# A change to a kernel

A Trainium2 kernel in raw Bass. Each change is traced through the code before it is run; then its result is given, and at the end why.

## The inputs

From the reference program:

~~~python
D_MODEL = 2048
BATCH = 1
SEQ = 256
DEPTH = 1
HEAD_DIM = 128
GRID_W = 64
Q_BLOCK = 128
EPS = 1e-6
A_HEADS = D_MODEL // (2 * HEAD_DIM)
A_KV_HEADS = A_HEADS // 4
A_GROUP = A_HEADS // A_KV_HEADS
A_ROPE_THETA = 10000.0
AXIAL_DIM = HEAD_DIM // 2
B_VDIM = 2 * HEAD_DIM
B_HEADS = D_MODEL // (2 * B_VDIM)
PARTIAL_ROPE_DIM = HEAD_DIM // 4
PARTIAL_ROPE_THETA = 500000.0
A_Q = A_HEADS * HEAD_DIM
A_KV = A_KV_HEADS * HEAD_DIM
B_QK = B_HEADS * 2 * HEAD_DIM
B_V = B_HEADS * B_VDIM
D_IN = A_Q + 2 * A_KV + 2 * B_QK + B_V
D_MIX = A_Q + B_V
D_FF = 5632
DEPTH_2 = 2
CTX_LEN = 256
POOL_WIDTH = D_MODEL // 4
CONV_WIDTH = D_MODEL // 4
NA_WIDTH = D_MODEL - POOL_WIDTH - CONV_WIDTH
MIX_WIDTH = POOL_WIDTH + NA_WIDTH + CONV_WIDTH
POOL_WINDOWS = (2, 4, 8, 16)
POOL_GROUP = POOL_WIDTH // len(POOL_WINDOWS)
NA_HEAD_DIM = 64
NA_HEADS = NA_WIDTH // NA_HEAD_DIM
NA_KH = 8
NA_KW = 16
ROPE_THETA = 10000.0
CONV_K = 31
NORM_EPS = 1e-6
LN_EPS = 1e-5
OFF_A_V = 0
def setup_inputs(seed=0):
    out = dict(first_inputs(seed))
    for name, value in second_inputs(seed + 1).items():
        if name != "x":
            out[name + "_2"] = value
    return out
def setup_inputs(seed=0):
    import zlib
    import numpy as np
    out = dict(_drawn_inputs(seed))
    spreads = {}
    factors = {'ffn1_norm': 5.081,
     'mix_norm': 3.025,
     'a_q_norm': 8.0,
     'a_k_norm': 8.0,
     'b_q_norm': 4.934,
     'b_k_norm': 4.578,
     'b_subln': 5.887,
     'ffn2_norm': 8.0,
     'out_norm': 2.875,
     'ctx_2': 2.794,
     'b_mod_2': 8.0,
     'norm_g_2': 8.0,
     'pool_scale_2': 4.243,
     'na_rpb_2': 24.703,
     'conv_dw_b_2': 57.762,
     'conv_ln_g_2': 42.021,
     'conv_ln_b_2': 64.0,
     'conv_pw_b_2': 60.247,
     'final_norm_g_2': 21.201}
    for name, (base, spread) in spreads.items():
        noise = np.random.default_rng([zlib.crc32(name.encode()), seed]).standard_normal(out[name].shape)
        drawn = base * np.exp(spread * noise) if base else spread * noise
        out[name] = __import__('jax').numpy.asarray(drawn.astype(out[name].dtype))
    for name, factor in factors.items():
        out[name] = (out[name] * factor).astype(out[name].dtype)
    return out
~~~

## The kernel

This version passes the check below. Parts that the changes do not touch are left out, as marked.

~~~python
from contextlib import ExitStack
import numpy as np
import concourse.bass as bass
from concourse import mybir
F32 = mybir.dt.float32
F32R = mybir.dt.float32r
ACT = mybir.ActivationFunctionType
ALU = mybir.AluOpType
AX = mybir.AxisListType.X
P = 128
D = 2048
KT = D // P
L = 256
# ... lines 14 to 18 left out
HD = 128
A_HEADS, B_HEADS = 8, 4
SCALE = HD ** -0.5
LAMBDA_INIT = 0.2
NA_H, NA_D = 16, 64
GRID = 64
RPB_R, RPB_C = 15, 31
# ... lines 26 to 30 left out
LOOK = 2
RING = 4
KH = D // 2
MODS = 96
def rope_tables():
    t = np.arange(L, dtype=np.float32)
    rows, cols = np.floor(t / GRID).astype(np.float32), (t % GRID).astype(np.float32)
# ... lines 38 to 48 left out
def pool_matrices():
    m = np.zeros((len(POOLS), L, L), np.float32)
    for g, w in enumerate(POOLS):
        for t in range(L):
            lo, hi = max(t - w // 2, 0), min(t + (w - w // 2) - 1, L - 1)
# ... lines 54 to 56 left out
def bias_rows(rpb):
    q, k = np.arange(GRID)[:, None], np.arange(GRID)[None, :]
    first = np.clip(q - 8, 0, GRID - 16)
    cols = np.clip(k - q + RPB_C // 2, 0, RPB_C - 1)
    rows = np.arange(6)[None, :] + 5 - np.arange(2)[:, None]
    b = rpb[:, :, rows[:, None, :, None], cols[None, :, None, :]]
# ... lines 63 to 66 left out
        self.pieces, self.taken, self.groups, self.fulls, self.turns = pieces, taken, groups, fulls, turns
def build(nc, a, out, xs_dram):
    ctx = ExitStack()
    with ctx:
        sem_names = """raw0 raw1 raw2 raw3 hi_made lo_made pieces_used acc_done acc_taken tp_done tg_full tg_hi
# ... lines 72 to 81 stand in the diff
        def at(name, offset, shape, dt=F32):
            top[0] = max(top[0], base + offset + 4 * int(np.prod(shape[1:])))
            return nc.alloc_sbuf_tensor_at(name, shape, dt, offset=base + offset)
        K1 = 1024
        raw = at("raw", 0, [P, RING, 2 * CH])
        hi = at("hi", 16 * K1, [P, RING, CH], F32R)
        lo = at("lo", 24 * K1, [P, RING, CH], F32R)
        H = 32 * K1
        Q = 96 * K1
# ... lines 91 to 118 left out
        hT = [at("hT_hi", H, [P, KT, 2 * L], F32R), at("hT_lo", H + 32 * K1, [P, KT, 2 * L], F32R)]
        x4 = at("x4", Q, [P, 4, D])
        tm2 = at("tm2", Q + 32 * K1, [P, 2, CH])
        tm3 = at("tm3", Q + 40 * K1, [P, CH])
        sdg = at("sdg", Q + 100 * K1, [P, 4, P])
# ... lines 124 to 129 stand in the diff
        psc = at("psc", Q + 50 * K1, [P, CH])
        pdT = at("pdT", Q + 52 * K1, [P, 4, 2 * L])
        gatb = at("gatb", Q + 48 * K1, [P, 2, D])
# ... lines 133 to 141 left out
        pr = at("pr", H + 8 * K1, [P, 4, CH])
# ... lines 143 to 157 left out
        ident = keep("ident", [P, P])
# ... lines 159 to 178 left out
        mx = keep("mx", [P, 2, 2])
        nm4 = keep("nm4", [P, 4, 2])
        sm4 = keep("sm4", [P, 4, 2])
        rr4 = keep("rr4", [P, 4, 2])
# ... lines 183 to 191 left out
        acc = [ctx.enter_context(nc.psum_tensor(f"acc{i}", [P, CH], F32)) for i in range(4)]
# ... lines 193 to 195 left out
        phases = {}
        total = [0, 0, 0, 0, 0]
        def phase(name, pieces, taken, groups, fulls=0, turns=None):
            phases[name] = Phase(*total)
            for k, n in enumerate((pieces, taken, groups, fulls, groups if turns is None else turns)):
# ... lines 201 to 210 left out
        phase("at1", 0, 0, B_HEADS)
        phase("o1", 4 * 16, 8, 0)
        phase("n3", 0, 0, 8)
# ... lines 214 to 220 stand in the diff
            phase(f"n4{ly}", 0, 0, 32 if ly else 16, 32 if ly else 16, 0)
            phase(f"ca{ly}", 5 * 16, 5 * NT[ly], 0)
            for nm_, _, n, nt in SEGS[ly]:
                phase(f"s{ly}{nm_}", n * 16, n * nt, 0)
            phase(f"mx{ly}", 0, 0, 16, 0, 8)
# ... lines 226 to 232 left out
        TG = ((1, 0, 0, 0), (1, 1, 2, 1), (0, 0, 8, 0), (2, 0, 4, 1), (2, 1, 6, 0), (3, 0, 18, 1), (3, 1, 20, 0),
# ... lines 234 to 249 left out
        def o_done_at(eng, ph, n, t):
            if t == 0:
                eng.wait_ge(S["acc_done"], ph.done + n + 1)
            else:
                eng.wait_ge(S["pieces_used"], ph.pieces + O_END[n])
# ... lines 255 to 261 left out
        def wait(eng, name, value):
            if not isinstance(value, int) or value > 0:
                eng.wait_ge(S[name], value)
# ... lines 265 to 267 left out
        def kt_of(n):
            u, half = spot(n)
            return 2 * u + half
        def gate_at(nt, c, j):
            at_ = ((0, 8), (0, 9), (1, 3), (1, 4), (1, 7), (1, 8), (2, 3), (2, 4)) if nt == 4 else \
                ((0, 8), (1, 3), (2, 3), (3, 3))
            return [at_.index((c, j))] if (c, j) in at_ else []
        def strip_of(nt, i):
            return (i % 2, i // 2) if nt == 4 else (0, i)
        def o_bank(nt, k):
# ... lines 278 to 287 stand in the diff
        def x_kt(p):
            return p if p < 4 else p // 2 + 2 if p % 2 == 0 and p <= 26 else None
        def pool_places(ly):
# ... lines 291 to 302 left out
        def hi_piece(act, g):
            u, half = spot(g)
            if half == 0:
                act.wait_ge(S[f"raw{u % RING}"], 16 * (u // RING + 1))
            wait(act, "pieces_used", g + 1 - RING)
            act.activation(hi[:, g % RING, :], raw_piece(g), ACT.Copy).then_inc(S["hi_made"], 1)
        def lo_piece(dve, g):
            dve.wait_ge(S["hi_made"], g + 1)
            dve.tensor_tensor(lo[:, g % RING, :], raw_piece(g), hi[:, g % RING, :].bitcast(F32),
                              ALU.subtract).then_inc(S["lo_made"], 1)
# ... lines 313 to 319 left out
        def chunk_pieces(pe, src, nt, p0, kts, bank, free, after=None, before=None, apart=False, between=None):
            def high_product(j, t):
                if j == 0:
                    free(t)
                kt = kt_of(j)
                mm_high(pe, bank[t][:], src(0, kt, t), src(1, kt, t), (p0 + j) % RING, j == 0)
            def low_product(j, t):
                last = mm_low(pe, bank[t][:], src(0, kt_of(j), t), (p0 + j) % RING, j == kts - 1)
                if j == kts - 1 and t < nt - 1:
                    last.then_inc(S["acc_done"], 1)
                if t == nt - 1:
                    last.then_inc(S["pieces_used"], 1)
# ... lines 332 to 364 left out
        def bank_done(eng, ph, nt, c, t, kts=16):
            if t < nt - 1:
                eng.wait_ge(S["acc_done"], ph.done + (nt - 1) * c + t + 1)
            else:
                eng.wait_ge(S["pieces_used"], ph.pieces + kts * (c + 1))
# ... lines 370 to 410 left out
        def mod_load(eng, n):
            wait(eng, "mod_done", n - 1)
            ly, m = divmod(n, MODS)
            cols = slice(m // 2 * P, (m // 2 + 1) * P)
            eng.dma_start(mw[:, n % 2], a["wmt"][ly, cols, m % 2 * KH:(m % 2 + 1) * KH])\
               .then_inc(S[mod_landed(n)[0]], 16)
        block = ctx.enter_context(nc.Block())
        @block.sync
        def _(sp):
# ... lines 420 to 459 left out
            for ly in range(2):
# ... lines 461 to 483 left out
                last = phases[f"mx{ly}"]
# ... lines 485 to 498 left out
        def _(act):
# ... lines 500 to 643 left out
            def at1_side(s):
# ... lines 645 to 659 left out
                for g in now(T_AT, s - 5):
                    act.wait_ge(S["tq_done"], g + 1)
                    c0 = TG[g][2]
# ... lines 663 to 780 left out
            for ly in range(2):
                nt = NT[ly]
                z_side = (ca0_side, ca1_side)[ly]
                def ca_side(c, j, ly=ly, nt=nt, z_side=z_side):
                    z_side(c, j)
                    ph = phases[f"ca{ly}"]
                    if c in (2, 4) and 5 <= j < 5 + nt:
                        act.wait_ge(S["acc_taken"], ph.taken + c * nt)
                        t = j - 5
                        if c == 2:
                            act.activation(ca[:, 1, t], ca[:, 1, t], ACT.Sigmoid).then_inc(S["sig_made"], 1)
                        else:
                            act.activation(ca[:, 4, t], ca[:, 4, t], ACT.Silu).then_inc(S["ag_made"], 1)
                    if c == 3 and j in (2, 3, 8, 9):
                        k = (2, 3, 8, 9).index(j)
                        if k == 0:
                            act.wait_ge(S["pad_made"], 2 * (ly + 1))
                        act.wait_ge(S["yt_done"], 4 * ly + k + 1)
                        act.activation(yT[:, k, 0:nt // 2, PAD:PAD + L],
                                       tp[k % 2][:, 0:nt * P].rearrange("p (s n) -> p s n", n=L),
                                       ACT.Copy).then_inc(S["yt_taken"], 1)
                    if (c, j) in pool_places(ly)[1]:
                        g = pool_places(ly)[1].index((c, j))
                        act.wait_ge(S["pl_done"], 4 * ly + g + 1)
                        act.activation(pdT[:, g, 0:nt * P], cg[g % 2][:, 0:nt * P], ACT.Copy).then_inc(S["pl_taken"], 1)
                for n in range(LOOK):
                    z_side(0, n)
                stream(phases[f"ca{ly}"].pieces, 5, after=ca_side)
                def gate_c(c, j, ly=ly, nt=nt):
# ... lines 810 to 821 stand in the diff
                    k = (4 if ly else 0) + t
                    act.wait_ge(S["cz_done"], k + 1)
                    if t >= 2:
                        act.wait_ge(S["pw_done"], k - 1)
                    for c in range(4):
                        ins = act.activation(sT[:, t % 2, c * P:(c + 1) * P], cg[t % 2][:, c * P:(c + 1) * P], ACT.Silu,
# ... lines 828 to 830 left out
                def take_k(p):
                    act.wait_ge(S["cg_done"], cgs + 2 * p + 2)
                    act.activation(Tk[p % 2][:], cg[1][:], ACT.Copy).then_inc(S["cg_taken"], 1)
                def na_exp(u):
                    s = u % 4
                    act.wait_ge(S["m_ready"], 16 + u0 + u + 1)
                    if kinds[u % U][1] < 2:
                        act.activation(pr[:, s], pr[:, s], ACT.Exp, bias=nm4[:, s, 0:1], scale=-1.0,
                                       accum_out=sm4[:, s, 0:1]).then_inc(S["p_made"], 1)
                    else:
                        for t in range(2):
                            cols = slice(t * L, (t + 1) * L)
                            ins = act.activation(pr[:, s, cols], pr[:, s, cols], ACT.Exp, bias=nm4[:, s, t:t + 1], scale=-1.0,
                                                 accum_out=sm4[:, s, t:t + 1])
                        ins.then_inc(S["p_made"], 1)
                def na_pt(u):
                    act.wait_ge(S["pt_done"], u0 + u + 1)
                    act.wait_ge(S["o_done"], 12 + v0 + max(u // 2 - 1, 0))
                    act.activation(pt[:, u % 4], tp[u % 2][:], ACT.Copy).then_inc(S["pt_taken"], 1)
# ... lines 850 to 859 left out
                G = U // 2
# ... lines 861 to 865 left out
                if G == 2:
                    take_k(1)
                na_groups(step, nt)
                units += 8 * U
                cgs += 16
                def o_hi(n, ly=ly, nt=nt):
                    ph, dst = phases[f"mx{ly}"], hT[0][:, kt_of(n), 0:nt * P]
                    if n in O_TURNED:
                        k = O_TURNED.index(n)
                        act.wait_ge(S["tp_done"], ph.turns + k + 1)
# ... lines 876 to 882 stand in the diff
                    for i in gate_at(nt, c, j - 6):
                        who, k = strip_of(nt, i)
                        act.wait_ge(S["gs_done"], 8 * ly + i + 1)
                        act.activation(gatb[:, who, k * CH:(k + 1) * CH], cg[i % 2][:], ACT.Copy).then_inc(S["gs_taken"], 1)
# ... lines 887 to 911 left out
            act.wait_ge(S["rs_made"], norms[0])
            act.wait_ge(S["w_made"], x_w[0] + 8)
            act.activation(x4[:, 0], x4[:, 0], ACT.Copy, scale=zs[:, 0:1]).then_inc(S["y_made"], 1)
            act.wait_ge(S["y_made"], 1)
# ... lines 916 to 918 left out
        def _(dve):
# ... lines 920 to 924 left out
                dve.tensor_tensor(dst, src, dst_hi, ALU.subtract).then_inc(S["tg_lo"], 1)
# ... lines 926 to 965 left out
            def z_full(ph, src, n, streams):
                f0 = ph.fulls + later(streams)
                wait(dve, "tg_lo", ph.groups - ph.fulls + f0 + n - 1)
                cols = slice(streams[0] * L, (streams[-1] + 1) * L)
                dve.tensor_tensor(tm2[:, n % 2, cols], src[:, kt_of(n), cols], cg[int(streams == (1,))][:, cols], ALU.mult)\
                   .then_inc(S["tg_full"], 1)
            def z_lo(ph, n, streams):
                kt = kt_of(n)
                dve.wait_ge(S["tg_hi"], ph.groups + later(streams) + n + 1)
                for who in streams:
                    cols = slice(who * L, (who + 1) * L)
# ... lines 977 to 980 left out
            def mod_part(n):
# ... lines 982 to 986 left out
                dst = modp[:, m % 2, ly * (MODS // 2) + m // 2]
# ... lines 988 to 991 left out
            def gate_up(ph, gates, ly, extra):
                def u_lo(c, f):
                    cols = slice(4 * c + 2 * f, 4 * c + 2 * f + 2)
# ... lines 995 to 1092 left out
            def proj_take(pos, t):
                if t == 0 and 3 <= pos <= 6:
                    dve.wait_ge(S["tq_done"], (2, 5, 7, 9)[pos - 3])
                dst = kav[:, t] if pos == 0 else qkc[:, (pos - 1) % 2, t] if pos < 7 else vd[:, t, (pos - 7) * CH:(pos - 6) * CH]
# ... lines 1097 to 1100 left out
            def axial_tables(k):
                g = gbc[:, k].rearrange("p (b s n) -> p b s n", b=2, s=2)
                dve.tensor_tensor(tA[:, k, 0], ropa[:, 0], both_tiles(gbc[:, k], HD), ALU.mult)
                for t in range(2):
                    dst, sn = (v.rearrange("p (b s n) -> p b s n", b=2, s=2) for v in (tA[:, k, 1, t], ropa[:, 1, t]))
# ... lines 1106 to 1143 left out
            def k_scaled(pos, t):
                nh, c0 = (2, 0) if pos == 0 else (4, 4 * pos - 2)
# ... lines 1146 to 1180 left out
                dve.tensor_copy(ob[:, h], tp[1][:].rearrange("p (t n) -> p t n", n=L)).then_inc(S["o_taken"], 1)
# ... lines 1182 to 1271 left out
                dve.tensor_tensor(xv, acc[2 * (c % 2) + t][:], xv, ALU.add).then_inc(S["acc_taken"], 1)
# ... lines 1273 to 1294 left out
                dve.tensor_tensor(v, v, gain, ALU.mult).then_inc(S["w_made"], 1)
# ... lines 1296 to 1317 left out
                dve.tensor_tensor(cst[:, t], x1[:, t, 3 * CH:D], ogc[:], ALU.mult).then_inc(S["w_made"], 1)
# ... lines 1319 to 1356 left out
                    dve.tensor_tensor(tm3[:], acc[3][:], gatb[:, 1, 3 * CH:D], ALU.mult).then_inc(S["tmp_made"], 1)
                    dve.wait_ge(S["tmp_made"], 16)
                    xv = x4[:, 3, 3 * CH:D]
                    dve.tensor_tensor(xv, tm3[:], xv, ALU.add).then_inc(S["acc_taken"], 1)
# ... lines 1361 to 1375 left out
            for ly in range(2):
# ... lines 1377 to 1380 left out
                    dve.tensor_copy(ca[:, CA[i][1], t], acc[first_bank(nt, i) + t][:]).then_inc(S["acc_taken"], 1)
                z_side = (ca0_side, ca1_side)[ly]
                def ca_side(c, j, ly=ly, nt=nt, z_side=z_side):
# ... lines 1384 to 1387 left out
                        dve.tensor_tensor(ca[:, 0, t], ca[:, 0, t], ca[:, 1, t], ALU.mult).then_inc(S["glu_made"], 1)
# ... lines 1389 to 1392 left out
                    if c == 4 and j in ((9, 10, 14, 15) if ly == 0 else (14, 15)):
# ... lines 1394 to 1397 left out
                        dve.wait_ge(S["ag_made"], 4 * ly + t + 1)
                        link(dve.tensor_tensor(ya[:, t], cg[t % 2][:], psc[:], ALU.mult))
                        dve.tensor_tensor(ya[:, t], ya[:, t], ca[:, 4, t], ALU.mult).then_inc(S["py_taken"], 1)
# ... lines 1401 to 1403 left out
                dve.wait_ge(S["yt_taken"], 4 * ly + 4)
                ns_ = nt // 2
                def rope(c, j, ly=ly):
                    p, r = divmod(16 * c + j - LOOK, 4)
                    xv = qkvg[:, 0:2, 0:2, p * P:(p + 1) * P]
                    if r == 0:
                        dve.wait_ge(S["na_in"], 32 * (ly + 1))
                        wait(dve, "st_dve", 8 * ly + p)
# ... lines 1412 to 1421 left out
                    else:
                        dve.wait_ge(S["rot_made"], 3 * (8 * ly + p + 1))
                        dve.tensor_tensor(xv, rot[:, 0], rot[:, 1], ALU.add).then_inc(S["st_dve"], 1)
                for nm_, c0, n_, snt in SEGS[ly]:
                    def tap(i, s, c0=c0):
                        j = i + c0
                        dve.wait_ge(S["conv_step"], j * 16 + (132 * ly + s + 1))
                        c, kk = s % 4, s // 4
                        yv = yT[:, c, 0:ns_, bass.ds(j * 4 + kk, L)]
# ... lines 1431 to 1436 stand in the diff
                    stream(phases[f"s{ly}{nm_}"], n_, snt, take4, extra=tap, after=rope if nm_ == "v" else None)
                for t in range(nt):
                    dve.wait_ge(S["cf_done"], (4 if ly else 0) + t + 1)
                    link(dve.bn_stats(bn[:, t], acc[t][:]))
# ... lines 1441 to 1444 left out
                dve.wait_ge(S["cf_sd"], ly + 1)
                link(dve.reciprocal(sv[:, 0:nt], sv[:, 0:nt]))
                U = 6 if nt == 4 else 4
                u0, v0, kinds = units, units // 2, kinds_of(nt)
                dve.wait_ge(S["acc_taken"], phases[f"mx{ly}"].taken)
                cg0 = 12 + 16 * ly
                G = U // 2
# ... lines 1452 to 1455 left out
                def na_max(u):
                    s = u % 4
                    e, t = kinds[u % U]
                    dve.wait_ge(S["s_done"], 16 + u0 + u + 1)
# ... lines 1460 to 1462 left out
                    if t < 2:
                        first = (2 * (u // U) + e) * 6 * GRID + (2 - 2 * t) * GRID
                        w = ball[:, first:first + L]
                        both = bass.AP(tensor=w.tensor, offset=w.offset, ap=[w.ap[0], [NA_H * 6 * GRID - first, 2], [1, L]])
                        dve.tensor_tensor_reduce(pr[:, s].rearrange("p (s n) -> p s n", n=L),
                                                 acc[e][:].rearrange("p (s n) -> p s n", n=L), both, -1.0, 3e38, ALU.add,
                                                 ALU.min, nm4[:, s, 0:1]).then_inc(S["m_ready"], 1)
                    else:
                        for k in range(2):
                            cols = slice(k * L, (k + 1) * L)
# ... lines 1473 to 1501 stand in the diff
                        if g + 1 < 8 * G:
                            na_max(u)
                    na_out(g - 1)
                dve.wait_ge(S["gc_made"], 4 * ly + nt)
                def conv_gate(t):
# ... lines 1507 to 1512 left out
                    for k in range(2):
                        cols = slice(k * L, (k + 1) * L)
                        ins = dve.tensor_tensor(r2[k], tp[t % 2][:, cols], cpb[:, cols], ALU.add)
                    link(ins)
                    for k in range(2):
                        cols = slice(k * L, (k + 1) * L)
                        ins = dve.tensor_tensor(gC[:, t, cols], r2[k], gC[:, t, cols], ALU.mult)
                    ins.then_inc(S["yc_made"], 1)
                for t in range(nt):
                    if t >= 2:
                        dve.wait_ge(S["cz_done"], (4 if ly else 0) + t - 1)
                    dve.tensor_scalar(zb[:, t % 2], acc[t][:], mv[:, t, 0:1], sv[:, t:t + 1], ALU.subtract,
                                      ALU.mult).then_inc(S["z_made"], 1)
                    if t >= 2:
                        conv_gate(t - 2)
                conv_gate(nt - 2)
# ... lines 1529 to 1537 stand in the diff
                units += 8 * U
# ... lines 1539 to 1550 stand in the diff
                    cols = bass.ds(i * CH, CH)
                    if t == 0:
                        if i == 0:
                            dve.wait_ge(S["x4r_in"], 32 if ly == 0 else 48)
                        dve.wait_ge(S["gs_taken"], 8 * ly + nt // 2 * (i + 1))
                    dve.wait_ge(S["acc_taken"], phases[f"o2{ly}"].taken + t - 1 + nt * i)
                    dve.tensor_tensor(tm2[:, t % 2], acc[first_bank(nt, i) + t][:], gatb[:, t // 2, cols], ALU.mult)\
                       .then_inc(S["tmp_made"], 1)
                    v = (16 if ly else 0) + t + 1 + nt * i
                    dve.wait_ge(S["tmp_made"], v)
                    xv = x4[:, t, cols]
                    dve.tensor_tensor(xv, tm2[:, t % 2], xv, ALU.add).then_inc(S["acc_taken"], 1)
                def o2_side(c, j, ly=ly, nt=nt):
                    if c == 0 and j < 16:
                        o_low(j)
                    for i in gate_at(nt, c, j):
                        who, k = strip_of(nt, i)
                        wait(dve, "gs_done", 8 * ly + i - 1)
                        if i == 0:
                            dve.wait_ge(S["tp_done"], phases[f"mx{ly}"].turns + 4)
                        dve.tensor_tensor(dg[:, i % 2].rearrange("p (k n) -> p k n", n=P),
                                          ident[:].unsqueeze(1).broadcast_to([P, 4, P]),
                                          mG[:, ly, who, 4 * k:4 * k + 4].unsqueeze(2).broadcast_to([P, 4, P]),
                                          ALU.mult).then_inc(S["gate_diag"], 1)
# ... lines 1575 to 1608 left out
            dve.tensor_scalar(x4[:, 1], x4[:, 1], zs[:, 1:2], None, ALU.mult).then_inc(S["y1_made"], 1)
        @block.tensor
        def _(pe):
# ... lines 1612 to 1615 left out
            def z_turn(src, t0, d0):
                for f in range(2):
                    z_turned[0] += 1
                    wait(pe, "zt_taken", z_turned[0] - 2)
                    for k in range(2):
                        for t in range(2):
                            cols = slice(d0 + (2 * f + k) * P, d0 + (2 * f + k + 1) * P)
# ... lines 1623 to 1643 left out
            def gate_up(ph, nph, gates, turn):
# ... lines 1645 to 1654 left out
                for c in range(FC):
                    p0 = ph.pieces + 32 * c
                    for j in range(32):
# ... lines 1658 to 1661 left out
                        for t in range(2):
# ... lines 1663 to 1670 left out
                            if kt == KT - 1:
                                pe.wait_ge(S["lo_made"], p0 + j + 1)
                                last = mm_low(pe, acc[2 * half + t][:], h1[0][:, kt, t * P:(t + 1) * P],
# ... lines 1674 to 1676 left out
                        if kt < KT - 1:
                            pe.wait_ge(S["lo_made"], p0 + j + 1)
                            for t in range(2):
                                last = mm_low(pe, acc[2 * half + t][:], h1[0][:, kt, t * P:(t + 1) * P],
                                              (p0 + j) % RING, False)
                        last.then_inc(S["pieces_used"], 1)
# ... lines 1683 to 1687 left out
            def down_proj(ph, gates, u_turn, after, apart=False):
                def last_rows(j):
                    pe.wait_ge(S["tg_lo"], ph.groups - (2 if kt_of(j) < FT - 4 else 0))
# ... lines 1691 to 1694 left out
                for c in range(4):
# ... lines 1696 to 1700 left out
                    chunk_pieces(pe, lambda h, kt, t: uT[h][:, kt, t * P:(t + 1) * P], 2, ph.pieces + DK * c, DK,
                                 acc[2 * (c % 2):2 * (c % 2) + 2], free, lambda j, c=c: beside(c, j),
                                 last_rows if c == 0 else None, apart and c == 3)
            def pair_stream(ph, src, chunks, odd):
                for c in range(chunks):
                    b = first_bank(2, c + odd)
                    chunk_pieces(pe, src, 2, ph.pieces + 16 * c, 16, acc[b:b + 2],
                                 lambda t, c=c: pe.wait_ge(S["acc_taken"], ph.taken + 2 * (c - 2) + t + 1))
            def stream(ph, src, chunks, nt, before):
                for c in range(chunks):
# ... lines 1711 to 1716 stand in the diff
                        wait(pe, "acc_taken", ph.taken + 2 * (c - 2) + t + 1)
                    def used(h, kt, t, c=c):
                        if c == 0 and ready and (h, t) == (0, 0):
                            ready(kt)
                        return src(h, kt, t)
                    chunk_pieces(pe, used, 2, ph.pieces + 16 * c, 16, acc[2 * (c % 2):2 * (c % 2) + 2], free,
# ... lines 1723 to 1725 left out
            def hT_tile(h, kt, t):
                return hT[h][:, kt, t * P:(t + 1) * P]
            pe.wait_ge(S["cols_taken"], 2)
            fill(acc[3], 4)
            pe.wait_ge(S["const_in"], 16 * 2)
            pe.transpose(acc[0][:, 0:NV], vrow[:], ident[0:NV, 0:NV]).then_inc(S["cols_made"], 1)
# ... lines 1732 to 1736 left out
            def rows_turn():
                pe.wait_ge(S["tg_lo"], phases["n1"].groups + 7)
# ... lines 1739 to 1756 left out
            def heads_turn(g):
                pos, half, _, bank = TG[g]
# ... lines 1759 to 1765 left out
                for e in range(2):
                    for t in range(2):
                        c0 = (2 * half + e) * HD
# ... lines 1769 to 1791 left out
            def head_values(q):
                pe.wait_ge(S["cg_taken"], q + 1)
                wait(pe, "oh_lo", q)
                c0 = (2 + q // 4) * HD
# ... lines 1796 to 1842 left out
            for c, kt0, n in O_PARTS:
# ... lines 1844 to 1847 left out
                for k in range(n):
# ... lines 1849 to 1857 left out
                    for t in range(2):
                        last = mm_low(pe, acc[2 * (c % 2) + t][:], oT_hi[:, kt, t * P:(t + 1) * P], (ph.pieces + i) % RING,
# ... lines 1860 to 1893 left out
            def z_stream(ph, nph, nt, after):
                for p in range(32 if nt == 2 else 0):
# ... lines 1896 to 1906 left out
                    for t in range(2):
                        last = mm_low(pe, acc[2 * c + t][:], hT_tile(0, kt, t), (ph.pieces + p) % RING, j == KT - 1)
# ... lines 1909 to 1920 left out
            for ly in range(2):
                nt = NT[ly]
                def ca_side(c, j, ly=ly, nt=nt):
                    if ly:
                        ca1_side(c, j)
                    if (c, j) == (2, 13) or (c, j) == (3, 3):
                        c0 = 0 if c == 2 else 2
                        pe.wait_ge(S["glu_made"], 4 * ly + nt)
                        wait(pe, "zt_taken", z_turned[0])
                        if c0:
                            pe.wait_ge(S["yt_taken"], 4 * ly + 2)
                        for k in range(c0, c0 + 2):
                            for t in range(nt):
                                ins = pe.transpose(tp[k % 2][:, t * P:(t + 1) * P], ca[:, 0, t, k * P:(k + 1) * P], ident[:])
                            ins.then_inc(S["yt_done"], 1)
                    if (c, j) in pool_places(ly)[0]:
                        g = pool_places(ly)[0].index((c, j))
                        if g == 0:
                            pe.wait_ge(S["ca_const_in"], 48 * (ly + 1))
                            pe.wait_ge(S["acc_taken"], phases[f"ca{ly}"].taken + 3 * nt)
                            pe.wait_ge(S["tg_lo"], phases[f"ca{ly}"].groups)
                        if g >= 2:
                            pe.wait_ge(S["pl_taken"], 4 * ly + g - 1)
# ... lines 1944 to 1947 left out
                        ins.then_inc(S["pl_done"], 1)
                    if c == 4 and j in ((4, 5, 10, 11) if ly == 0 else (9, 10)):
                        t = ((4, 5, 10, 11) if ly == 0 else (9, 10)).index(j)
                        if t == 0:
                            pe.wait_ge(S["pl_taken"], 4 * ly + 4)
                        if t >= 2:
                            pe.wait_ge(S["py_taken"], 4 * ly + t - 1)
                        for g in range(4):
                            ins = pe.matmul(cg[t % 2][:, g * P:(g + 1) * P], pdT[:, g, t * P:(t + 1) * P], wpool[:, g, :],
                                            start=True, stop=True)
                        ins.then_inc(S["py_done"], 1)
                z_stream(phases[f"ca{ly}"], phases[f"n4{ly}"], nt, ca_side)
# ... lines 1960 to 1966 stand in the diff
                    before = snt
                pe.wait_ge(S["py_taken"], 4 * ly + nt)
                fill(cg[0], 4)
                pe.wait_ge(S["conv_step"], 132 * (ly + 1))
                pe.wait_ge(S["yt_taken"], 4 * (ly + 1))
                for t in range(nt):
                    pe.wait_ge(S["acc_taken"], phases[f"mx{ly}"].taken - 4 + t + 1)
                    for c in range(4):
                        ins = pe.transpose(acc[t][:, c * P:(c + 1) * P], cv[:, c, t * P:(t + 1) * P], ident[:])
# ... lines 1976 to 1992 left out
                U = 6 if nt == 4 else 4
                u0, v0, kinds = units, units // 2, kinds_of(nt)
                G = U // 2
                def staged(p):
                    pe.wait_ge(S["st_dve"], 8 * ly + p + 1)
# ... lines 1998 to 2002 left out
                def na_scores(g):
                    pair, t = g // G, kinds[2 * g % U][1]
                    if g % G == 0:
                        pe.wait_ge(S["cg_taken"], cgs + 2 * pair + 2)
                    pe.wait_ge(S["m_ready"], 16 + u0 + 2 * g)
                    q, kk = Tq[pair % 2], Tk[pair % 2]
                    for tt in range(1 if t < 2 else 2):
                        for e in range(2):
                            r = slice(e * NA_D, (e + 1) * NA_D)
                            if t < 2:
                                ins = pe.matmul(acc[e][:], q[r, t * P:(t + 1) * P], kk[r, :], start=True, stop=True)
                            else:
                                ins = pe.matmul(acc[e][:, tt * L:(tt + 1) * L], q[r, L + tt * P:L + (tt + 1) * P],
                                                kk[r, L:2 * L], start=True, stop=True)
# ... lines 2017 to 2041 stand in the diff
                                            qkvg[:, 2, first + j, pair_cols(0, g // G, e * NA_D, NA_D)],
                                            pt[:, (2 * g + e) % 4, j * w:(j + 1) * w], start=(j == 0), stop=(j == n - 1))
                    ins.then_inc(S["o_done"], 1)
                def step(g):
                    p = g // G
                    if g % G == (G - 2) and p < 7:
                        staged(p + 1)
                    if g + 1 < 8 * G:
                        na_scores(g + 1)
# ... lines 2051 to 2057 stand in the diff
                for t in range(nt):
                    if t + 1 < nt:
                        normed_turn(t + 1)
# ... lines 2061 to 2076 left out
                pe.wait_ge(S["pt_taken"], units)
                ring = 8 // nt
                def o_turn(n, ly=ly, nt=nt, ring=ring):
                    ph, kt, k = phases[f"mx{ly}"], kt_of(n), O_TURNED.index(n)
                    if k >= ring:
                        pe.wait_ge(S["tg_lo"], ph.groups + O_TURNED[k - ring] + 1)
                    if k in (2, 3):
                        pe.wait_ge(S["o_taken"], o_total(ly + 1))
                    for t in range(nt):
                        src = ya[:, t, kt * P:(kt + 1) * P] if kt < 4 else gC[:, t, (kt - 12) * P:(kt - 11) * P]
# ... lines 2087 to 2123 left out
        def _(pool):
# ... lines 2125 to 2180 left out
def kernel(**inputs):
# ... lines 2182 to 2189 left out
    arrays.update(cosa=cosa, sina=sina, cosb=cosb, sinb=sinb, cosn=cosn, sinn=sinn, pmat=pool_matrices(),
                  ident=np.eye(P, dtype=np.float32))
# ... lines 2192 to 2198 left out
~~~

## The check

Each version is built for the chip and then run in the instruction-level simulator with its race detector on. The run must end, and the outputs must be finite and agree with the reference within bounds. A version can fail by a data race, a semaphore race, a deadlock, NaN or inf, wrong values, a read of memory that it has not written, or a refusal by the build. The simulator fills memory that was never written with NaN and refuses most reads of bytes that still belong to an earlier tile.

## Change 1, to the kernel above

~~~diff
--- before.py
+++ after.py
@@ -72,10 +72,10 @@
             tg_lo ss_made var_made sd_made const_in rows_in cols_made cols_taken gate_act dve_step
              x_in0 x_in1 x_in2 x_in3 sq_made oh_hi oh_lo rope_in roped qk_ss qk_sd cg_done cg_taken s_done m_ready p_made pn_made
             o_done o_taken lam_e ob_made x4_in xs_out ctx_in c_raw c_again modg0 modg1 modd0 modd1 mod_done silu_c
-            ca_const_in glu_made gates_made yt_done yt_taken pl_done pl_taken py_done py_taken pad_made
+            ca_const_in glu_made yt_done yt_taken pl_done pl_taken py_done py_taken pad_made
             conv_step cf_in cf_done z_made cz_done s_made pw_done yc_made na_in bias_in nil_made rot_made
-            st_dve pt_done pt_taken gs_done gs_taken x4r_in fin_in y_out gate_diag rs_made cf_sd zt_done zt_taken w_made og_in s_diag sbc_done mods_made y1_made sig_made ag_made gc_made hq_made tq_done tq_taken
-            tmp_made y_made gr_made gt_done gt_taken""".split()
+            st_dve pt_done pt_taken gs_done gs_taken x4r_in fin_in y_out gate_diag rs_made pr_made cf_sd zt_done zt_taken w_made og_in s_diag sbc_done mods_made y1_made sig_made ag_made gc_made hq_made tq_done tq_taken
+            tmp_made y_made""".split()
         S = {n: ctx.enter_context(nc.semaphore(n)) for n in sem_names}
         base = (nc.sbuf_base + 63) // 64 * 64
         top = [base]
@@ -124,6 +124,7 @@
         zst2 = at("zst2", Q + 64 * K1, [P, KT, 2 * L])
         sqj2 = at("sqj2", Q + 36 * K1, [P, 2, CH])
         qkvg = at("qkvg", Q, [P, 4, 4, 2 * CH])
+        gT = at("gT", Q + 48 * K1, [P, 8, 2 * L])
         ca = at("ca", Q, [P, 5, 4, CH])
         pmat = at("pmat", Q + 40 * K1, [P, 2, 4, L])
         wpool = at("wpool", Q + 48 * K1, [P, 4, P])
@@ -214,7 +215,7 @@
         phase("g2", FC * 32, FC * 2, 2 * FC)
         phase("d2", 4 * DK, 8, 0)
         SEGS = [[(nm_, 2 * k, 2, 4) for k, nm_ in enumerate("qkvg")],
-                [("q", 0, 2, 2), ("k", 2, 2, 4), ("v", 4, 2, 4), ("g", 6, 2, 2)]]
+                [("q", 0, 2, 2), ("k", 2, 2, 4), ("v", 4, 2, 4), ("g", 6, 2, 4)]]
         NT = [4, 2]
         CA = ((10, 0), (11, 1), (0, 3), (1, 4), (12, 2))
         for ly in range(2):
@@ -278,10 +279,10 @@
             return tp[k % 2][:] if nt == 4 else (tp[0], tp[1], acc[2], acc[3])[k % 4][:, 0:L]
         O_TURNED = (0, 1, 2, 3, 12, 13, 14, 15)
         def head_rows(nt, n):
-            k = kt_of(n) - 4
-            return qkvg[:, 3, 0:nt, k * P:(k + 1) * P]
-        def tok_tiles(v):
-            return v.rearrange("p (t n) -> p t n", n=P)
+            return gT[:, kt_of(n) - 4, 0:nt * P]
+        def g_bank(nt, c, b):
+            off = c % 2 * L if nt == 2 else 0
+            return acc[b][:, off:off + nt * P]
         def shared(p):
             m, r = divmod(p, 4)
             return m % 2, 4 * (m // 2) + r
@@ -810,12 +811,17 @@
                     if c == 0 and 5 <= j < 5 + nt:
                         act.wait_ge(S["acc_taken"], phases[f"ca{ly}"].taken + 5 * nt)
                         act.activation(gC[:, j - 5], ca[:, 2, j - 5], ACT.Silu).then_inc(S["gc_made"], 1)
-                for k, (nm_, _, n_, _) in enumerate(SEGS[ly]):
+                for k, (nm_, _, n_, _) in enumerate(SEGS[ly][0:3]):
                     stream(phases[f"s{ly}{nm_}"].pieces, n_, after=gate_c if k == 0 else None)
+                ph = phases[f"s{ly}g"]
+                for c in range(2):
+                    for j in range(LOOK, 16 + LOOK):
+                        hi_piece(act, ph.pieces + 16 * c + j)
+                    for b in range(4):
+                        bank_done(act, ph, 4, c, b)
+                        act.activation(gT[:, 4 * c + b, 0:nt * P], g_bank(nt, c, b), ACT.Silu).then_inc(S["acc_taken"], 1)
                 U = 6 if nt == 4 else 4
                 u0, v0, kinds = units, units // 2, kinds_of(nt)
-                act.wait_ge(S["acc_taken"], phases[f"mx{ly}"].taken)
-                act.activation(qkvg[:, 3, 0:nt], qkvg[:, 3, 0:nt], ACT.Silu).then_inc(S["gates_made"], 1)
                 act.wait_ge(S["z_made"], (5 if ly else 0) + 1)
                 act.activation(sv[:, 0:nt], sv[:, 0:nt], ACT.Sqrt).then_inc(S["cf_sd"], 1)
                 for t in range(nt):
@@ -876,7 +882,7 @@
                         act.activation(dst, o_bank(nt, k), ACT.Copy).then_inc(S["tg_hi"], 1)
                     else:
                         act.wait_ge(S["o_taken"], o_total(ly + 1))
-                        act.activation(tok_tiles(dst), head_rows(nt, n), ACT.Copy).then_inc(S["tg_hi"], 1)
+                        act.activation(dst, head_rows(nt, n), ACT.Copy).then_inc(S["tg_hi"], 1)
                 def o2_side(c, j, ly=ly, nt=nt):
                     if c == 0 and j < 16:
                         o_hi(j)
@@ -1431,6 +1437,12 @@
                         av = cv[:, c, 0:nt * P].rearrange("p (s n) -> p s n", n=L)
                         dve.scalar_tensor_tensor(out=av, in0=yv, scalar=dw[:, ly, bass.ds(j * 16 + s, 1)], in1=av,
                                                  op0=ALU.mult, op1=ALU.add).then_inc(S["conv_step"], 1)
+                    if nm_ == "g":
+                        for i in range(n_):
+                            for j in range(LOOK, 16 + LOOK):
+                                lo_piece(dve, phases[f"s{ly}g"].pieces + 16 * i + j)
+                                tap(i, j - LOOK)
+                        break
                     def take4(i, t, c0=c0, nm_=nm_, snt=snt):
                         bank = acc[first_bank(snt, i + (nm_ == "q")) + t]
                         dve.tensor_copy(qkvg[:, c0 // 2, t, bass.ds(i * CH, CH)], bank[:]).then_inc(S["acc_taken"], 1)
@@ -1473,29 +1485,29 @@
                             ins = dve.tensor_tensor_reduce(pr[:, s, cols], acc[e][:, cols], nil, -1.0, 3e38, ALU.add, ALU.min,
                                                            nm4[:, s, k:k + 1])
                         ins.then_inc(S["m_ready"], 1)
-                def na_gate(g):
+                def na_norm(g):
                     s, t = 2 * g % 4, kinds[2 * g % U][1]
                     n = 2 if t == 2 else 1
                     dve.wait_ge(S["p_made"], 16 + u0 + 2 * g + 2)
-                    wait(dve, "gr_made", v0 + g - 1)
+                    wait(dve, "pr_made", u0 + 2 * g - 2)
                     link(dve.reciprocal(rr4[:, s:s + 2, 0:n], sm4[:, s:s + 2, 0:n]))
-                    for k in range(n):
-                        gv = qkvg[:, 3, t + k, g // G * P:(g // G + 1) * P].rearrange("p (e d) -> p e d", d=NA_D)
-                        ins = dve.tensor_tensor(gv, gv, rr4[:, s:s + 2, k:k + 1].broadcast_to([P, 2, NA_D]), ALU.mult)
-                    ins.then_inc(S["gr_made"], 1)
+                    for e in range(2):
+                        for k in range(n):
+                            cols = slice(k * L, 2 * L if n == 1 else (k + 1) * L)
+                            ins = dve.tensor_scalar(pr[:, s + e, cols], pr[:, s + e, cols], rr4[:, s + e, k:k + 1], None,
+                                                    ALU.mult)
+                        ins.then_inc(S["pr_made"], 1)
                 def na_out(g):
                     t = kinds[2 * g % U][1]
                     n = 2 if t == 2 else 1
-                    cols = slice(g % 2 * L, g % 2 * L + n * P)
-                    block = qkvg[:, 3, t:t + n, g // G * P:(g // G + 1) * P]
-                    dve.wait_ge(S["gt_done"], v0 + g + 1)
-                    dve.tensor_copy(block, tok_tiles(acc[3][:, cols])).then_inc(S["gt_taken"], 1)
+                    block = gT[:, g // G, t * P:(t + n) * P]
                     dve.wait_ge(S["o_done"], 12 + v0 + g + 1)
-                    dve.wait_ge(S["gt_taken"], v0 + g + 1)
-                    dve.tensor_tensor(block, tok_tiles(acc[2][:, cols]), block, ALU.mult).then_inc(S["o_taken"], 1)
+                    dve.tensor_tensor(block, acc[2][:, g % 2 * L:g % 2 * L + n * P], block, ALU.mult)\
+                       .then_inc(S["o_taken"], 1)
                 def step(g):
                     p = g // G
-                    na_gate(g - 1)
+                    if g < 8 * G:
+                        na_norm(g)
                     if g % G == (G - 2) and p < 7:
                         take_q(p + 1)
                     for u in (2 * g + 2, 2 * g + 3):
@@ -1529,9 +1541,9 @@
                 take_q(0)
                 conv_gate(nt - 1)
                 dve.wait_ge(S["yc_made"], (4 if ly else 0) + nt)
-                dve.wait_ge(S["gates_made"], ly + 1)
                 for u in range(4):
                     na_max(u)
+                na_norm(0)
                 if G == 2:
                     take_q(1)
                 na_groups(step, nt)
@@ -1539,12 +1551,8 @@
                 def o_low(n, ly=ly, nt=nt):
                     dve.wait_ge(S["tg_hi"], phases[f"mx{ly}"].groups + n + 1)
                     high, low = (h[:, kt_of(n), 0:nt * P] for h in hT)
-                    if n in O_TURNED:
-                        dve.tensor_tensor(low, o_bank(nt, O_TURNED.index(n)), high.bitcast(F32),
-                                          ALU.subtract).then_inc(S["tg_lo"], 1)
-                    else:
-                        dve.tensor_tensor(tok_tiles(low), head_rows(nt, n), tok_tiles(high.bitcast(F32)),
-                                          ALU.subtract).then_inc(S["tg_lo"], 1)
+                    src = o_bank(nt, O_TURNED.index(n)) if n in O_TURNED else head_rows(nt, n)
+                    dve.tensor_tensor(low, src, high.bitcast(F32), ALU.subtract).then_inc(S["tg_lo"], 1)
                 for n in range(LOOK):
                     o_low(n)
                 def add_gated(i, t, ly=ly, nt=nt):
@@ -1711,6 +1719,35 @@
                     chunk_pieces(pe, src, nt, ph.pieces + 16 * c, 16, acc,
                                  lambda t, c=c: wait(pe, "acc_taken", ph.taken + nt * (c - 1) + t + 1 if c else
                                                      ph.taken + min(t + 1 - before, 0)))
+            def turned_stream(ph, chunks, nt):
+                for c in range(chunks):
+                    p0 = ph.pieces + 16 * c
+                    def high_product(j, b):
+                        if j == 0 and (c == 0 or nt == 4):
+                            pe.wait_ge(S["acc_taken"], ph.taken + 4 * (c - 1) + b + 1)
+                        w = hi[:, (p0 + j) % RING, b * P:(b + 1) * P]
+                        for h in range(2):
+                            pe.matmul(g_bank(nt, c, b), w, hT[h][:, kt_of(j), 0:nt * P], start=(j == 0 and h == 0), stop=False)
+                    def low_product(j, b):
+                        last = pe.matmul(g_bank(nt, c, b), lo[:, (p0 + j) % RING, b * P:(b + 1) * P],
+                                         hT[0][:, kt_of(j), 0:nt * P], start=False, stop=j == 15)
+                        if j == 15 and b < 3:
+                            last.then_inc(S["acc_done"], 1)
+                        if b == 3:
+                            last.then_inc(S["pieces_used"], 1)
+                    for j in range(16):
+                        if 0 < j < 15:
+                            pe.wait_ge(S["hi_made"], p0 + j + 1)
+                            for b in range(4):
+                                high_product(j, b)
+                            pe.wait_ge(S["lo_made"], p0 + j + 1)
+                            for b in range(4):
+                                low_product(j, b)
+                        else:
+                            pe.wait_ge(S["lo_made"], p0 + j + 1)
+                            for b in range(4):
+                                high_product(j, b)
+                                low_product(j, b)
             def stream2(ph, src, chunks, after, ready=None):
                 for c in range(chunks):
                     def free(t, c=c):
@@ -1960,7 +1997,9 @@
                 pe.wait_ge(S["tg_lo"], phases[f"ca{ly}"].groups)
                 before = nt
                 for nm_, _, n_, snt in SEGS[ly]:
-                    if snt == 2:
+                    if nm_ == "g":
+                        turned_stream(phases[f"s{ly}g"], n_, nt)
+                    elif snt == 2:
                         pair_stream(phases[f"s{ly}{nm_}"], hT_tile, n_, int(nm_ == "q"))
                     else:
                         stream(phases[f"s{ly}{nm_}"], hT_tile, n_, snt, before=before)
@@ -2017,25 +2056,18 @@
                             if t < 2 or tt:
                                 ins.then_inc(S["s_done"], 1)
                 def na_turn(u):
-                    pe.wait_ge(S["p_made"], 16 + u0 + u + 1)
+                    pe.wait_ge(S["pr_made"], u0 + u + 1)
                     pe.wait_ge(S["pt_taken"], max(u0 + u - 1, 0))
                     for j in range(4):
                         src = pr[:, u % 4, j * P:(j + 1) * P] if kinds[u % U][1] < 2 else \
                             pr[:, u % 4, (j % 2) * L + j // 2 * P:(j % 2) * L + j // 2 * P + P]
                         ins = pe.transpose(tp[u % 2][:, j * P:(j + 1) * P], src, ident[:])
                     ins.then_inc(S["pt_done"], 1)
-                def na_gate(g):
-                    t, c0 = kinds[2 * g % U][1], g % 2 * L
-                    pe.wait_ge(S["gr_made"], v0 + g + 1)
-                    pe.wait_ge(S["o_taken"], B_HEADS + v0 + max(g - 1, 0))
-                    for k in range(2 if t == 2 else 1):
-                        ins = pe.transpose(acc[3][:, c0 + k * P:c0 + (k + 1) * P],
-                                           qkvg[:, 3, t + k, g // G * P:(g // G + 1) * P], ident[:])
-                    ins.then_inc(S["gt_done"], 1)
                 def na_values(g):
                     t, c0 = kinds[2 * g % U][1], g % 2 * L
                     w, first, n = (P, 0, 4) if t < 2 else (L, 2, 2)
                     pe.wait_ge(S["pt_taken"], u0 + 2 * g + 2)
+                    pe.wait_ge(S["o_taken"], B_HEADS + v0 + max(g - 1, 0))
                     for j in range(n):
                         for e in range(2):
                             ins = pe.matmul(acc[2][e * NA_D:(e + 1) * NA_D, c0:c0 + w],
@@ -2051,7 +2083,6 @@
                     for u in (2 * g, 2 * g + 1):
                         if g < 8 * G:
                             na_turn(u)
-                    na_gate(g - 1)
                     na_values(g - 1)
                 fill(cg[0], 6)
                 normed_turn(0)
~~~

### Trace

1. The hunks in order.
- Semaphores: `gates_made`, `gr_made`, `gt_done`, `gt_taken` go; `pr_made` comes.
- New `gT` [P, 8, 512] fp32 at Q+48K.
- Layer 1 segment "g" counts 4 takes per chunk instead of 2.
- `head_rows` reads `gT`; new `g_bank` slices `acc[b]`.
- ScalarE: own loop for "g", Silu from PSUM into `gT`, increments `acc_taken`; old Silu and its `acc_taken` wait removed.
- `o_hi` reads `gT`.
- VectorE: "g" does only `lo_piece` and `tap`.
- `na_gate` becomes `na_norm` (scales `pr`); `na_out` multiplies into `gT`; `step` calls `na_norm(g)`.
- `gates_made` wait removed, `na_norm(0)` added to the prologue.
- `o_low` reads `gT`.
- TensorE: `turned_stream`; `na_turn` waits on `pr_made`; `na_gate` removed, its `o_taken` wait moved to `na_values`.

2. Space of `gT`. 8 × 512 × 4 = 16384 bytes, Q+48K to Q+64K. The old slot `qkvg[:, 3]` is 4 × 1024 × 4 = 16384 bytes at 3 × 16K = Q+48K: the same bytes. `zst2` lies higher, so the total is unchanged. Are `wpool`, `psc`, `pdT` done before the first Silu write? Their TensorE readers precede `py_done`, and matmuls complete in program order, as the Trainium skill's PSUM page states, so `acc_done` of "g" follows them. The VectorE read of `psc` sits before the `take4` increments of `acc_taken` that TensorE awaits, with a `link` on it whose body is left out. The later writer `gatb` runs in o2, behind the `gate_diag` wait on `tp_done` turns + 4; turns 2 and 3 wait on `o_total(ly + 1)`. The first `gatb` write is at j − 6 = 8, j = 14, against `o_hi`/`o_low` of heads 4 to 11; the `gs_done` increment is left out.

3. Bank reuse in `turned_stream`. Chunk 0 waits `ph.taken - 4 + b + 1`: the four takes of v's last chunk, bank b each, since v has snt = 4 in both layers. Layer 0, chunk 1 waits `ph.taken + b + 1`, met by the Silu of (0, b). Layer 1 (nt = 2), chunk 1 has no wait: `if j == 0 and (c == 0 or nt == 4)`. It writes `acc[b][:, 256:512]` while ScalarE reads `acc[b][:, 0:256]` for chunk 0. The same PSUM page says that a TensorE write and a ScalarE read in one bank and quadrant collide even at disjoint columns, so an order is required.

4. Is there an indirect order? ScalarE emits for c = 0 `hi_piece` p+2 to p+17, then the four Silus, then p+18 onward. TensorE chunk 1, j = 0, needs only `lo_made` p+17, that is piece p+16, whose high half is issued before the Silus. `hi_piece(p+17)` waits `pieces_used >= p+14`; Silu b = 0 waits `acc_done` ph.done + 1, Silu b = 3 waits `pieces_used` p+16. As soon as TensorE ends j = 15 it runs j = 0 of chunk 1 on banks 0, 1, 2, 3, and j = 1 (piece p+17, also already made). ScalarE's Silu on bank 3 starts at that very point. Only j = 2 needs `hi_made` p+19, issued after the Silus. So j = 0 and j = 1 write banks 0 to 3 with nothing ordering them against the four Silu reads. This is an unordered same-bank pair in layer 1, on every schedule. The byte ranges are disjoint, and `start=True` clears only bits after chunk 0's group has closed, so values alone would survive in a byte-level model.

5. Counts of `acc_done`. `bank_done(act, ph, 4, c, b)` waits done + 3c + b + 1; TensorE gives 3 per chunk at j = 15. How `ph.done` is derived is left out; pieces 32, takes 8 fit the changed SEGS entry. The later wait `phases[mx].taken - 4 + t + 1` for t = 0, 1 in layer 1 maps to Silu (1, 0), (1, 1) on banks 0, 1. Banks 2 and 3 are covered through the kept `dve.wait_ge(S["acc_taken"], phases[mx].taken)`, which also puts every Silu write of `gT` before `na_out`.

6. Two engines on `acc_taken`. ScalarE's first increment needs `acc_done` of bank 0, which follows TensorE's waits at j = 0 for all four VectorE takes. The VectorE increments in o2 follow its wait on mx.taken. Each wait value has one possible producer.

7. Prologue `na_norm(0)` and `step`. The new `step(g)` has `if g < 8 * G: na_norm(g)`, and the prologue also calls `na_norm(0)`. Does `step(0)` exist? The old `step` called `na_gate(g - 1)` and `na_out(g - 1)` unguarded, and the prologue already does `na_max(0..3)`, while `step(g)` covers u = 2g+2, 2g+3, which for g = 0 would repeat 2 and 3. So g runs from 1 to 8G, and `na_norm` covers 0 to 8G−1 once each; `pr_made` totals 16G = 8U, matching `units += 8 * U`. The body of `na_groups` is left out.

8. Slot reuse of `pr` and deadlock. VectorE `step(1)`: `na_norm(1)` waits `p_made` 16+u0+4, the exps of u = 2, 3, fed by prologue `na_max`. Then `na_max(4)` overwrites slot 0, behind its `s_done` wait, which TensorE's `na_scores(2)` meets after `na_turn(0)`; lines 1460 to 1462 are left out. TensorE `na_turn(0)`, `na_turn(1)` wait `pr_made` u0+1, u0+2 from the prologue. TensorE `step(1)`: `na_scores(2)` waits `m_ready` 16+u0+4 (prologue), `na_turn(2)` waits `pr_made` u0+3 from `na_norm(1)`, which precedes `na_max(4)`. Last trip g = 8G: no norm, `na_out(8G-1)` waits `o_done`. No cycle shows. `rr4` slots s, s+1 are rewritten at g+2; `wait pr_made u0+2g-2` covers both readers of g−2.

9. `na_out`. Successive groups write disjoint `gT` blocks. `na_values(g)` waits `o_taken` for g−2 only and writes the other half of `acc[2]` while `na_out(g-1)` may read; TensorE reaches it after `na_turn(2g+3)`, which waits on `na_norm(g+1)`, issued after `na_out(g-1)`. In the old code the `na_gate` wait had the same value, with `gr_made` of g, issued in `step(g+1)` after `na_out(g-1)` in `step(g)`. The chain has the same shape, and it rests on a later VectorE increment.

10. Values and legality. `hi`, `lo`, `hT` are all float32r; output width 512 or 256 fits a bank. Products hi·hi, hi·lo, lo·hi give [feature, token], matching `gT[:, 4c+b]` and the pair index g // G. Normalising `pr` before P·V equals the old scaling of the gate. Layer 1 computes tokens 0:256, as the old snt = 2 did.

11. Weighing. The firm fault is step 4: in layer 1, chunk 1's matmuls at j = 0 and 1 write `acc[0..3]` with no wait against ScalarE's Silu reads of those banks. It holds on every schedule; the only escape is a detector that compares bytes and not banks. The `gatb` overlap is earlier in time but only possible. The forecast is a data race, a PSUM bank conflict.

Verdict before the run: it fails with a data race (chance of passing: 33 in 100).

### Result

The version failed with a data race.

~~~text
PsumBankConflict: PSUM bank conflict (core 0): DVE READ(acc2) and the earlier PE WRITE(acc2) both use PSUM bank 2, partitions 0-31, and nothing orders them: the earlier instruction is PE instruction #11206 and engine DVE is only synchronized with PE instructions through #11203.
Prior Instruction I-30721 :  PE Matmult out=[dt.float32@acc2_set+256:[[512, 64], [1, 256]]] in=[dt.float32@pt_113_set+1280:[[2048, 128], [1, 256]], dt.float32@qkvg_93_set+12160:[[16384, 128], [1, 64]]] start_tensor_calc=False stop_tensor_calc=True tile_size=(128, 64) tile_position=(0, 0) 
Current Instruction I-14020 : DVE TensorTensor wait:S[o_done]>=35 out=[dt.float32@gT_94_set+3712:[[4096, 128], [1, 128]]] in=[dt.float32@acc2_set:[[512, 128], [1, 128]], dt.float32@gT_94_set+3712:[[4096, 128], [1, 128]]] op=AluOpType.mult  update:S[o_taken]++1
~~~

## Trying a fix

The DVE line waits `o_done` 35 = 12 + v0 + g + 1, so with v0 = 0 it is layer 0's `na_out(22)`; gT+3712 = 7 * 512 + 128 agrees. The PE write at acc2+256, 256 wide, is `na_values(23)`. Its moved `o_taken` wait, 4 + 22, covers only `na_out(0)` to `na_out(21)`. Earlier trips borrow order from `na_turn`'s `pr_made`; trip 24 skips it through `if g < 8 * G`. The change removed PE `na_gate`, whose `gr_made` wait covered that trip too. The repair here makes `na_values(g)` await `na_out(g - 1)`, count B_HEADS + v0 + g, at the writer. The same slip, disjoint halves of one bank, stands in `turned_stream`: layer 1's chunk 1 skips its `acc_taken` wait. Step 4 found it; it is mended too.

~~~diff
--- before.py
+++ after.py
@@ -1724,5 +1724,5 @@
                     p0 = ph.pieces + 16 * c
                     def high_product(j, b):
-                        if j == 0 and (c == 0 or nt == 4):
+                        if j == 0:
                             pe.wait_ge(S["acc_taken"], ph.taken + 4 * (c - 1) + b + 1)
                         w = hi[:, (p0 + j) % RING, b * P:(b + 1) * P]
@@ -2068,5 +2068,5 @@
                     w, first, n = (P, 0, 4) if t < 2 else (L, 2, 2)
                     pe.wait_ge(S["pt_taken"], u0 + 2 * g + 2)
-                    pe.wait_ge(S["o_taken"], B_HEADS + v0 + max(g - 1, 0))
+                    pe.wait_ge(S["o_taken"], B_HEADS + v0 + g)
                     for j in range(n):
                         for e in range(2):
~~~

Every `na_values(g)` now follows the read of `acc[2]` by `na_out(g - 1)`, the last trip included. No cycle arises: `na_out(g - 1)` needs only `na_values(g - 1)`, and the VectorE work before it needs scores and turns issued earlier. Layer 1's chunk 1 awaits the four Silus, which need only chunk 0. Layer 1 has not been reached by the run, so its counts and the `gatb` overlap remain the risk. A pass is likely. Chance of passing: 82 in 100.

The patched version passed the check.

The run confirms the repair in the simulator; the version was not run on a chip. The second hunk, in `na_values`, cures the reported fault. `turned_stream` was mended in the same run, so neither hunk is proven alone. In layer 1, chunk 1's first matmul into each bank no longer overlaps that bank's Silu. The argument against a cycle also rested on left-out lines, among them the body of `na_groups` and lines 1460 to 1462 in `na_max`.

## Why change 1 failed

The rule comes from the Trainium skill's PSUM page: two engines need an order per bank and quadrant, even at disjoint columns. On a chip an overlap raises `PSUM_COLLISION` and the read can return wrong data (not run).

The original kernel shared the bank too. There the VectorE `na_gate(g - 1)` incremented `gr_made` after the previous group's `na_out`, and TensorE awaited it before `na_values(g - 1)`.

The trace in hindsight. The verdict was right, but it rested on another fault than the one reported: step 4's layer 1 conflict in `turned_stream`. The reported pair is in layer 0, at the place step 9 closed.

Step 9, "TensorE reaches it after `na_turn(2g+3)`": false for g = 23, since `step(24)` issues no `na_turn`. "The chain has the same shape": the old `na_gate(g - 1)` was unguarded; the new chain ends one trip early.

Step 11 therefore named a fault that the run did not reach, and missed the one reported. Step 4's conflict stands by the code, though no run reported it; the patched version lacks it, waiting at `if j == 0:` in both layers. The message settles step 11's doubt: the detector compares banks. Steps 2, 5, 7 and 8 rested on left-out lines.

To carry over. When a change removes or moves a wait in a pipelined loop where two engines touch the same quadrant of one PSUM bank, follow the remaining indirect order through every trip, the last included, where a guard such as `if g < 8 * G` can drop the instruction that carried it.
